# A change to a kernel

A Trainium2 kernel in Tile. Each change is traced through the code before it is run; then its result is given, and at the end why.

## The inputs

From the reference program:

~~~python
D_MODEL = 1024
BATCH = 1
SEQ = 256
DEPTH = 2
DEC_BATCH = 8
DEC_SEQ = 4
PAST_LEN = 2048
PAGE_SIZE = 128
N_MIXERS = 2
N_GDN_LAYERS = (DEPTH + 1) // 2
N_SSM_LAYERS = DEPTH // 2
CONV_WIDTH = 4
EPS = 1e-6
GDN_QK_HEADS = 8
GDN_V_HEADS = 16
GDN_HEAD_DIM = 128
GDN_QK_DIM = GDN_QK_HEADS * GDN_HEAD_DIM
GDN_V_DIM = GDN_V_HEADS * GDN_HEAD_DIM
GDN_CONV_DIM = 2 * GDN_QK_DIM + GDN_V_DIM
GDN_PROJ = GDN_CONV_DIM + GDN_V_DIM + 2 * GDN_V_HEADS
GDN_CHUNK = 64
SSM_D_INNER = 2 * D_MODEL
SSM_HEAD_DIM = 64
SSM_HEADS = SSM_D_INNER // SSM_HEAD_DIM
SSM_GROUPS = 4
SSM_STATE = 128
SSM_CONV_DIM = SSM_D_INNER + 2 * SSM_GROUPS * SSM_STATE
SSM_PROJ = SSM_D_INNER + SSM_CONV_DIM + SSM_HEADS
SSM_CHUNK = 64
FFN_HIDDEN = ((-(-8 * D_MODEL // 3) + 255) // 256) * 256
kernel_name = "hybrid_gdn_ssd_adaln_decode_step"
~~~

The reference program's inputs, by name, type and shape:

~~~text
x_prompt: float32 [1, 256, 1024]
x_sample: float32 [8, 4, 1024]
c_prompt: float32 [1, 1024]
c_sample: float32 [8, 1024]
state_gdn: float32 [1, 8, 16, 128, 128]
state_gdn_conv: float32 [1, 8, 3, 4096]
state_ssm: float32 [1, 8, 32, 64, 128]
state_ssm_conv: float32 [1, 8, 3, 3072]
w_mod: float32 [2, 1024, 6144]
b_mod: float32 [2, 6144]
norm_mix: float32 [2, 1024]
norm_ffn: float32 [2, 1024]
norm_final: float32 [1024]
gdn_w_in: float32 [1, 1024, 6176]
gdn_conv_w: float32 [1, 4, 4096]
gdn_a_log: float32 [1, 16]
gdn_dt_bias: float32 [1, 16]
gdn_norm: float32 [1, 128]
gdn_w_out: float32 [1, 2048, 1024]
ssm_w_in: float32 [1, 1024, 5152]
ssm_conv_w: float32 [1, 4, 3072]
ssm_conv_b: float32 [1, 3072]
ssm_a_log: float32 [1, 32]
ssm_dt_bias: float32 [1, 32]
ssm_d: float32 [1, 32]
ssm_norm: float32 [1, 2048]
ssm_w_out: float32 [1, 2048, 1024]
ffn_w_gate_up: float32 [2, 1024, 5632]
ffn_w_down: float32 [2, 2816, 1024]
~~~

## The kernel

This version passes the check below. Parts that the changes do not touch are left out, as marked.

~~~python
from contextlib import ExitStack
import concourse.bass as bass
import concourse.tile as tile
from concourse import mybir
from concourse._compat import with_exitstack
F32 = mybir.dt.float32
F32R = mybir.dt.float32r
I32 = mybir.dt.int32
AF = mybir.ActivationFunctionType
ALU = mybir.AluOpType
ADD, SUB, MUL, MIN, MAX = ALU.add, ALU.subtract, ALU.mult, ALU.min, ALU.max
P = 128
NP_ = 256
NS = 32
NT = NP_ + NS
NB = 8
DM = 1024
KD = DM // P
FFN = 2816
KF = FFN // P
EPS = 1e-6
@with_exitstack
def tile_hybrid_step(ctx: ExitStack, tc: tile.TileContext, I, O, dbg=None, stop=None):
    nc = tc.nc
    V, S, G, T, SY = nc.vector, nc.scalar, nc.gpsimd, nc.tensor, nc.sync
    def dump(name, ap):
        if dbg is not None and name in dbg:
# ... lines 28 to 39 stand in the diff
        v = t[:shape[0], :n]
        if len(shape) == 3:
            v = v.rearrange("p (a b) -> p a b", a=shape[1])
        elif len(shape) == 4:
            v = v.rearrange("p (a b c) -> p a b c", a=shape[1], b=shape[2])
        return v
    def mm(out, lhsT, rhs, start=True, stop=True):
        T.matmul(out, lhsT=lhsT, rhs=rhs, start=start, stop=stop)
    def stt(out, a, s, b, o0, o1):
        V.scalar_tensor_tensor(out=out, in0=a, scalar=s, in1=b, op0=o0, op1=o1)
    def tt(out, a, b, op):
        V.tensor_tensor(out=out, in0=a, in1=b, op=op)
    def ts(out, a, s1, s2, o0, o1=ALU.bypass):
        V.tensor_scalar(out=out, in0=a, scalar1=s1, scalar2=s2, op0=o0, op1=o1)
    def act(out, a, f, bias=0.0, scale=1.0, accum=None):
        if accum is None:
            S.activation(out=out, in_=a, func=f, bias=bias, scale=scale)
        else:
            S.activation(out=out, in_=a, func=f, bias=bias, scale=scale, accum_out=accum)
    def cp(out, a):
        S.activation(out=out, in_=a, func=AF.Copy)
    ident = const.tile([P, P], F32, name="ident")
    ones = const.tile([P, P], F32, name="ones")
    triU = const.tile([P, P], F32, name="triU")
    mKQ = const.tile([P, 2, P], F32, name="mKQ")
    mS = const.tile([P, 2, P], F32, name="mS")
# ... lines 66 to 69 left out
        G.affine_select(out=ap, in_=ap, pattern=pattern, compare_op=op, fill=fill, base=base,
                        channel_multiplier=cm)
# ... lines 72 to 82 left out
    for m, b0, c0, c1 in ((mS[:, 0, :], -1, 1, -1), (mS[:, 1, :], 0, 1, -1), (lstS[:, :], -1, -1, 1)):
# ... lines 84 to 94 left out
    hh = const.tile([P, KD, NT], F32R, name="hh")
    hl = const.tile([P, KD, NT], F32R, name="hl")
    vT = [const.tile([P, P], F32, name=f"vT{i}") for i in range(4)]
    csT = const.tile([P, KD, 32], F32, name="csT")
    with tc.tile_pool(name="boot", bufs=1) as bp:
# ... lines 100 to 108 left out
        for i, n in enumerate((P, P, NS)):
            t = bp.tile([P, DM], F32, name=f"xt{i}")
            src = I["x_prompt"][0, i * P:(i + 1) * P, :] if i < 2 else I["x_sample"].rearrange("b t d -> (b t) d")
# ... lines 112 to 144 left out
    nwg = const.tile([P, 1], F32, name="nwg")
    V.tensor_copy(nwg, vT[3][:, 16:17])
    raw_i = [0]
    def raw_tile(name):
        return wp.tile([P, 1024], F32, tag="raw", name=name, bufs=4)
    def sqt(name):
        return wp.tile([P, NT], F32, tag="sq", name=name, bufs=3)
    def mod_steps(l, s, m):
# ... lines 153 to 163 left out
        pt = pm([P, 2, P], "pt")
# ... lines 165 to 175 left out
    def queue_mods(l, ss_):
        for s in ss_:
            todo.append(mod_steps(l, s, mod[l, s]))
    def fill(n=1):
        while n > 0 and todo:
            try:
                next(todo[0])
                n -= 1
            except StopIteration:
                todo.pop(0)
    def flush():
        while todo:
            fill(1)
# ... lines 189 to 195 stand in the diff
        def rstd(self):
            r = wp.tile([P, NT], F32, tag="rs", name="rs", bufs=1)
            act(r, self.ss, AF.Ln, bias=eps, scale=1.0 / DM)
            act(r, r, AF.Exp, scale=-0.5)
            return r
        def apply(self, A, B):
            r = self.rstd()
            t = sqt("hs")[:, 0:256].rearrange("p (k t) -> p k t", k=KD)
            t4 = t.rearrange("p k (b t) -> p k b t", t=4)
            xs = x[:, :, NP_:NT].rearrange("p k (b t) -> p k b t", t=4)
            bc = lambda a: a[:, :, 1:9].unsqueeze(3).to_broadcast([P, KD, NB, 4])
            tt(t4, xs, bc(A), MUL)
            tt(t, t, r[:, NP_:NT].unsqueeze(1).to_broadcast([P, KD, NS]), MUL)
# ... lines 209 to 216 left out
    def residual(k, ps, gt):
        stt(x[:, k, 0:NP_], ps[:, 0:NP_], gt[:, k, 0:1], x[:, k, 0:NP_], MUL, ADD)
        u = wp.tile([P, NS], F32, tag="ru", name="ru", bufs=2)
        tt(u.rearrange("p (b t) -> p b t", t=4), ps[:, NP_:NT].rearrange("p (b t) -> p b t", t=4),
           gt[:, k, 1:9].unsqueeze(2).to_broadcast([P, NB, 4]), MUL)
        tt(x[:, k, NP_:NT], x[:, k, NP_:NT], u, ADD)
    def dense_chunk(ps, W, c0, k0, nk, nK, xh, xl):
        r = raw_tile("rw")
        n = nk * 256
        SY.dma_start(r[:, :n].rearrange("p (k c) -> p k c", c=256),
                     W[k0 * P:(k0 + nk) * P, c0:c0 + 256].rearrange("(k p) c -> p k c", p=P))
        wh = wp.tile([P, 1024], F32R, tag="wh", name="wh", bufs=2)
        wl = wp.tile([P, 1024], F32R, tag="wl", name="wl", bufs=2)
        cp(wh[:, :n], r[:, :n])
        tt(wl[:, :n], r[:, :n], wh[:, :n].bitcast(F32), SUB)
        for m in range(2):
            for k in range(nk):
                o = k * 256 + m * P
                kk = k0 + k
# ... lines 236 to 253 stand in the diff
        rv = r[:, :KD * 32].rearrange("p (k c) -> p k c", c=32)
        SY.dma_start(rv, W[:, c0:c0 + 32].rearrange("(k p) c -> p k c", p=P))
        wh = wp.tile([P, 1024], F32R, tag="wh", name="wh32", bufs=2)
        wl = wp.tile([P, 1024], F32R, tag="wl", name="wl32", bufs=2)
        G.memset(wh.bitcast(F32), 0.0)
        G.memset(wl.bitcast(F32), 0.0)
        whv = wh.rearrange("p (k c) -> p k c", c=P)
        wlv = wl.rearrange("p (k c) -> p k c", c=P)
        cp(whv[:, :, 0:32], rv)
        tt(wlv[:, :, 0:32], rv, whv[:, :, 0:32].bitcast(F32), SUB)
        for k in range(KD):
            mm(ps, whv[:, k, :], xh[:, k, :], start=(k == 0), stop=False)
# ... lines 266 to 285 left out
        V.reciprocal(out=q, in_=q)
# ... lines 287 to 297 left out
    class Conv:
        def __init__(self, sp, cw, hist_src, nblk, out_p, out_s, bias):
            self.sp, self.cw, self.bias = sp, cw, bias
            self.hist_src, self.out_p, self.out_s = hist_src, out_p, out_s
            self.h = self.o = None
        def group(self, g):
            sp = self.sp
# ... lines 305 to 312 left out
        def block(self, ps, c):
            sp, cw = self.sp, self.cw
            if c % 4 == 0:
                self.group(c // 4)
            e = ext[ext_i[0] % 3]
            ext_i[0] += 1
            ev = e[:, 259:315].rearrange("p (b s) -> p b s", s=7)
            G.tensor_copy(ev[:, :, 0:3], self.h[:, c % 4, :].rearrange("p (b s) -> p b s", s=3))
            cp(e[:, 3:259], ps[:, 0:NP_])
            cp(ev[:, :, 3:7], ps[:, NP_:NT].rearrange("p (b t) -> p b t", t=4))
            G.tensor_copy(self.o[:, c % 4, :].rearrange("p (n s) -> p n s", s=3),
                          e[:, 256:319].rearrange("p (n s) -> p n s", s=7)[:, :, 0:3])
            a = sp.tile([P, 312], F32, tag="cva", name="cva", bufs=2)
            if self.bias:
                ts(a, e[:, 0:312], cw[:, 0, c:c + 1], cw[:, 4, c:c + 1], MUL, ADD)
            else:
                ts(a, e[:, 0:312], cw[:, 0, c:c + 1], None, MUL)
            for k in range(1, 4):
                stt(a, e[:, k:312 + k], cw[:, k, c:c + 1], a, MUL, ADD)
            if c % 4 == 3:
                po = pm([27, 512], "po")
                for k in range(4):
                    T.transpose(po[:, k * P:(k + 1) * P], self.o[:, k, :], ident)
                ot = sp.tile([27, 512], F32, tag="cot", name="cot", bufs=1)
                cp(ot, po)
                g = c // 4
                SY.dma_start(self.out_p[:, g * 512:(g + 1) * 512], ot[0:3])
                SY.dma_start(self.out_s[:, :, g * 512:(g + 1) * 512].rearrange("b s c -> (b s) c"), ot[3:27])
            return a
        @staticmethod
        def silu(a, out_p, out_s, split=False):
            src = a[:, 0:256]
            act(out_p, src.rearrange("p (c t) -> p c t", c=2) if split else src, AF.Silu)
            act(out_s.rearrange("p (b t) -> p b t", t=4), smp(a), AF.Silu)
    def smp(t):
        return t[:, 256:312].rearrange("p (b s) -> p b s", s=7)[:, :, 3:7]
    bteA = const.tile([P, 4], F32, name="bteA")
    elS = const.tile([P, 4, 4, NB], F32, name="elS")
# ... lines 351 to 367 stand in the diff
        S.dma_start(dtb, I["gdn_dt_bias"][0].partition_broadcast(P))
        S.dma_start(nea, I["gdn_a_log"][0].partition_broadcast(P))
        act(nea, nea, AF.Exp)
        ts(nea, nea, -1.0, None, MUL)
        p0s = ExitStack()
        p0 = p0s.enter_context(tc.tile_pool(name="gp0", bufs=1))
        pba = dense32(W, 6144, hh, hl)
        ba = p0.tile([32, 384], F32, name="ba")
        cp(ba[:, 0:NP_], pba[0:32, 0:NP_])
        cp(ba[:, NP_:384].rearrange("p (q t) -> p q t", q=4),
           pba[0:32, NP_:NT].unsqueeze(1).to_broadcast([32, 4, NS]))
# ... lines 379 to 391 left out
        nA = gp.tile([P, 4], F32, name="nA")
# ... lines 393 to 406 left out
        cumd = dram.tile([16, 256], F32, name="cumd")
# ... lines 408 to 421 left out
        nb = gp.tile([P, 2, 16], F32, name="nb")
# ... lines 423 to 428 left out
        ec = gp.tile([P, 2, 20], F32, name="ec")
# ... lines 430 to 432 left out
        cbs = gp.tile([P, 4, P], F32, name="cbs")
# ... lines 434 to 436 left out
        bte = gp.tile([P, 2, 16], F32, name="bte")
        el1 = gp.tile([P, 16], F32, name="el1")
        tt(bte, plast, cum, SUB)
        act(bte, bte, AF.Exp)
        tt(bte, bte, beta[:, 0:2, :], MUL)
        act(el1, plast[:, 1, :], AF.Exp)
        p0s.close()
        act(elS, cbs.rearrange("p i (q b t) -> p i q b t", q=4, t=4)[:, :, :, :, 3], AF.Exp)
        kqt = [pjt(F32, f"kq{j}") for j in range(8)]
        kq = lambda c, j, x: kqt[j][:, (2 * c + x) * P:(2 * c + x + 1) * P]
        KA = gp.tile([P, 2, P], F32, name="KA")
        ss = gp.tile([P, 2, 18], F32, name="ssq")
        rs = gp.tile([P, 18], F32, name="rs36")
        rq = gp.tile([P, 18], F32, name="rq")
# ... lines 451 to 473 stand in the diff
                Conv.silu(cv.block(ps[m], j), kqt[j][:, 0:512].rearrange("p (c y) -> p c y", y=P)[:, 1:4:2, :],
                          kqs[:, j // 4, 1, j % 4, :], split=True)
                for c in range(2):
                    T.transpose(pk[:, c, m, :], kq(c, j, 1), ident)
# ... lines 478 to 483 stand in the diff
            D = p1.tile([P, 32, 32], F32, name="D")
            for b in range(4):
                SY.dma_start(D[32 * b:32 * b + 32], cumq[b].partition_broadcast(32))
            for p_ in range(4):
                ps = dense(W, 1024 + p_ * 256, KD, hh, hl)
                pk = pm([P, 2, 2, P], "pkt")
                for m in range(2):
                    j = 2 * p_ + m
                    kf = sp.tile([P, 256], F32, tag="kf", name="kf")
                    Conv.silu(cv.block(ps[m], 8 + j), kf, ksr[:, j, :])
                    for c in range(2):
                        T.transpose(pk[:, c, m, :], kf[:, c * P:(c + 1) * P], ident)
                for m in range(2):
# ... lines 497 to 503 stand in the diff
                sumsq(0, 16 + r, pk[:, r, :])
            cp(KA, pk)
            ts(ss[:, 0], ss[:, 0], EPS, None, ADD)
            newton_rsqrt(gp, rs, ss[:, 0, :], 18, "n18")
            for c in range(2):
                tt(Kt[:, c], Kt[:, c], rs[:, 8 * c:8 * c + 8].unsqueeze(2).to_broadcast([P, 8, P]), MUL)
                for jg in range(2):
                    pk = pm([P, 4, P], "pkb")
                    for i in range(4):
                        T.transpose(pk[:, i, :], Kt[:, c, 4 * jg + i, :], ident)
                    for i in range(4):
                        cp(kq(c, 4 * jg + i, 0), pk[:, i, :])
            tt(KA, KA, rs[:, 16:18].unsqueeze(2).to_broadcast([P, 2, P]), MUL)
            pk = pm([P, 2, P], "pkc")
# ... lines 518 to 537 left out
            Lt = p1.tile([P, 32, 32], F32, name="Lt")
            X = p1.tile([P, 32, 32], F32, name="X")
            G.memset(X, 0.0)
            G.memset(X.rearrange("p i c -> p (i c)")[:, 0:1024:33], 1.0)
            V.transpose(out=Lt, in_=D.rearrange("p n i -> p i n"))
            for jj in range(31):
                n, w = 31 - jj, jj + 1
                tm = p1.tile([P, 256], F32, tag="ftm", name="ftm")
                tv = tm[:, 0:n * w].rearrange("p (i c) -> p i c", c=w)
                tt(tv, Lt[:, jj + 1:32, jj:jj + 1].to_broadcast([P, n, w]),
# ... lines 548 to 561 stand in the diff
            sumsq(1, 16 + r, pk[:, r, :])
        ts(ss[:, 1], ss[:, 1], EPS, None, ADD)
        newton_rsqrt(gp, rq, ss[:, 1, :], 18, "n18")
        ts(rq, rq, 128.0 ** -0.5, None, MUL)
        tt(rq2, rq, rq, MUL)
# ... lines 567 to 664 stand in the diff
                else:
# ... lines 666 to 688 stand in the diff
            f4 = lambda a: a.rearrange("p a b -> p (a b)")
# ... lines 690 to 750 stand in the diff
            newton_rsqrt(p2, rr, oss, 2, "n2")
# ... lines 752 to 785 stand in the diff
        fp = fst.enter_context(tc.tile_pool(name=f"ffn{l}", bufs=1))
        ah = fp.tile([P, KF, NT], F32R, name="ah")
        al = fp.tile([P, KF, NT], F32R, name="al")
        W, WD = I["ffn_w_gate_up"][l], I["ffn_w_down"][l]
        work = late(fst)
        for p_ in range(KF // 2):
            pg = dense(W, p_ * 256, KD, hh, hl)
            gs = []
            for m in range(2):
                t = fp.tile([P, NT], F32, tag="gs", name="gs", bufs=4)
                act(t, pg[m], AF.Silu)
                gs.append(t)
            pu = dense(W, FFN + p_ * 256, KD, hh, hl)
            for m in range(2):
                k = 2 * p_ + m
                t = gs[m]
                tt(t, t, pu[m], MUL)
                cp(ah[:, k, :], t)
                tt(al[:, k, :], t, ah[:, k, :].bitcast(F32), SUB)
            fill(2)
            for _ in range(2):
                next(work, None)
# ... lines 808 to 814 stand in the diff
        cp(h_, src)
        vw = vw or (lambda a: a)
        for o, (c_, m_) in zip(outs, coefs):
            u = lp.tile([P, n], F32, tag="pu", name=nm + "u", bufs=2)
            act(u, src, AF.Copy, scale=m_)
            stt(o, vw(h_.bitcast(F32)), c_, vw(u), MUL, ADD)
    def late_gdn(fst):
        lp = fst.enter_context(tc.tile_pool(name="lateg", bufs=1))
        kB = lp.tile([P, 8, P], F32, name="kB")
        for r in range(2):
            G.tensor_copy(kB[:, 4 * r:4 * r + 4, :].rearrange("p j (b s t) -> p (j b) s t", s=4, t=4),
                          kqs[:, r, 0].rearrange("p q (b t) -> p (q b) t", t=4).unsqueeze(2).to_broadcast([P, 32, 4, 4]))
        KB = [lp.tile([P, 8 * P], F32R, name=f"KB{v}") for v in range(2)]
        for h2 in range(2):
            pk = pm([P, 4, P], "lk")
# ... lines 830 to 837 left out
        for q in range(4):
            pd = pm([P, 512], "ld")
# ... lines 840 to 843 left out
        for b in range(NB):
            bq, v = b // 2, b % 2
            s = slice(32 * bq, 32 * bq + 32)
            for r in range(2):
                s0 = lp.tile([P, 1024], F32, tag="st", name="s0u", bufs=4)
# ... lines 849 to 861 left out
    def ssm(gt1, nrm):
        W = I["ssm_w_in"][0]
        gst = ExitStack()
        gp = gst.enter_context(tc.tile_pool(name="sp0", bufs=1))
        yh = gp.tile([P, 16, NT], F32R, name="yh")
        yl = gp.tile([P, 16, NT], F32R, name="yl")
# ... lines 868 to 911 left out
        cumd = dram.tile([32, 256], F32, name="scumd")
# ... lines 913 to 943 left out
        sp = sps.enter_context(tc.tile_pool(name="sp1", bufs=2))
        cv = Conv(sp, cws, I["state_ssm_conv"][0], 24, O[5][0, 0], O[9][0], True)
        BC = gp.tile([P, 8, NP_], F32, name="BC")
        Bt = gp.tile([P, 2, 4, P], F32, name="Bt")
        for p_ in range(4):
# ... lines 949 to 960 left out
        for g in range(4):
# ... lines 962 to 993 left out
            pn = None
            for pp in range(4):
                cb = sp.tile([P, 2, NP_], F32, tag="scb", name="scb")
                SY.dma_start(cb, cumd[8 * g + 2 * pp:8 * g + 2 * pp + 2, :].partition_broadcast(P))
                D = sp.tile([P, 2, 384], F32, tag="sD", name="sDm", bufs=3)
# ... lines 999 to 1018 left out
                if pp == 0:
                    pn = pm([P, NP_], "spn")
# ... lines 1021 to 1036 left out
            so = sp.tile([P, 4, P], F32, tag="so", name="so", bufs=1)
# ... lines 1038 to 1041 left out
        s2 = gst.enter_context(tc.tile_pool(name="sp2", bufs=1))
# ... lines 1043 to 1046 left out
        cbs = s2.tile([P, 8, P], F32, name="scbs")
# ... lines 1048 to 1058 left out
        kms = s2.tile([P, 1056], F32, name="skms")
# ... lines 1060 to 1063 left out
        for b in range(NB):
            for h2 in range(2):
# ... lines 1066 to 1068 left out
                for gi in range(2):
                    g = 2 * h2 + gi
                    pt = pm([P, 4, P], "pht")
# ... lines 1072 to 1081 left out
        py = pm([P, 512], "apy")
# ... lines 1083 to 1098 left out
        act(f2(sq), y1f, AF.Square)
        pn = pm([P, P], "apn")
        for pp in range(4):
            mm(pn, ones, sq[:, pp, :], start=(pp == 0), stop=(pp == 3))
        r = s2.tile([P, P], F32, name="ars")
        act(r, pn, AF.Ln, bias=eps, scale=1.0 / 512)
        act(r, r, AF.Exp, scale=-0.5)
        tt(y1, y1, kg(nwssm), MUL)
        y1k = y1.rearrange("p k g t -> p k (g t)")
        tt(y1k, y1k, r.unsqueeze(1).to_broadcast([P, 4, P]), MUL)
        yv = lambda a: a[:, :, NP_:NT].rearrange("p (g k) t -> p k g t", k=4)
        cp(yv(yh), y1)
# ... lines 1111 to 1117 stand in the diff
        bB = lp.tile([P, 4, P], F32, name="bB")
        G.tensor_copy(bB.rearrange("p j (b s t) -> p (j b) s t", s=4, t=4),
                      BCs[:, 0].rearrange("p q (b t) -> p (q b) t", t=4).unsqueeze(2).to_broadcast([P, 32, 4, 4]))
        pk = pm([P, 4, P], "lb")
        for i in range(4):
            T.transpose(pk[:, i, :], bB[:, i, :], ident)
        BB = lp.tile([P, 4, 2, P], F32R, name="BB")
        pattern(lp, pk.rearrange("p a b -> p (a b)"), [BB[:, :, v, :] for v in range(2)],
# ... lines 1126 to 1145 left out
                    t = lp.tile([P, 1024], F32, tag="st", name="h0u", bufs=4).rearrange("p (k n) -> p k n", k=8)
# ... lines 1147 to 1165 left out
    nrm = Norm()
# ... lines 1167 to 1175 left out
    gt1, sh2, sc2, gt2 = [mod[0, s] for s in (2, 3, 4, 5)]
    nrm = Norm()
# ... lines 1178 to 1189 left out
    with tc.tile_pool(name="boot2", bufs=1) as bp:
        pr = bp.tile([P, 3, P], F32, name="pr")
# ... lines 1192 to 1216 left out
    nrm = Norm()
    ffn(0, gt2, nrm, late_gdn)
    dump("x0", x)
    sh1, sc1, gt1, sh2, sc2, gt2 = mods1
# ... lines 1221 to 1224 left out
    nrm = Norm()
# ... lines 1226 to 1230 left out
    nrm = Norm()
    ffn(1, gt2, nrm, late_ssm)
    dump("x1", x)
    with tc.tile_pool(name="fin", bufs=1) as fp:
# ... lines 1235 to 1238 left out
        for i, n in enumerate((P, P, NS)):
            yt = fp.tile([P, DM], F32, name="yt", tag="yt", bufs=3)
            for g in range(2):
                p_ = pm([P, 4, P], "py")
# ... lines 1243 to 1256 left out
def kernel(**inputs):
# ... lines 1258 to 1263 left out
    arrays, I, O = {}, {}, []
# ... lines 1265 to 1267 left out
        I[name] = nc.dram_tensor(f"in_{name}_dram", a.shape, _mybir.dt.from_np(a.dtype), kind="ExternalInput").ap()
    for i, shape in enumerate(_OUTS):
        O.append(nc.dram_tensor(f"out_{i}_dram", shape, _mybir.dt.float32, kind="ExternalOutput").ap())
# ... lines 1271 to 1274 left out
~~~

## The check

Each version is built for the chip and then run in the instruction-level simulator with its race detector on. The run must end, and the outputs must be finite and agree with the reference within bounds. A version can fail by a data race, a semaphore race, a deadlock, NaN or inf, wrong values, a read of memory that it has not written, or a refusal by the build. The simulator fills memory that was never written with NaN and refuses most reads of bytes that still belong to an earlier tile. Tile gives a tile its slot at its first write; tiles of one tag take their slots in the order in which the code first writes them, while other ready work may be reordered; a deadlock over slots is found when the kernel is built.

## Change 1, to the kernel above

~~~diff
--- before.py
+++ after.py
@@ -28,12 +28,12 @@
             SY.dma_start(dbg[name], ap)
     const = ctx.enter_context(tc.tile_pool(name="const", bufs=1))
     wp = ctx.enter_context(tc.tile_pool(name="wp", bufs=1))
-    psd = ctx.enter_context(tc.tile_pool(name="psd", bufs=4, space=bass.MemoryType.PSUM))
-    psm = ctx.enter_context(tc.tile_pool(name="psm", bufs=3, space=bass.MemoryType.PSUM))
+    psd = ctx.enter_context(tc.tile_pool(name="psd", bufs=3, space=bass.MemoryType.PSUM))
+    psm = ctx.enter_context(tc.tile_pool(name="psm", bufs=2, space=bass.MemoryType.PSUM))
     pss = ctx.enter_context(tc.tile_pool(name="pss", bufs=1, space=bass.MemoryType.PSUM))
     dram = ctx.enter_context(tc.tile_pool(name="dram", bufs=1, space=bass.MemoryType.DRAM))
-    def pm(shape, name):
-        t = psm.tile([P, 512], F32, tag="m", name=name)
+    def pm(shape, name, tag="f"):
+        t = psm.tile([P, 512], F32, tag=tag, name=name)
         n = 1
         for s in shape[1:]:
             n *= s
@@ -189,7 +189,7 @@
     class Norm:
         def add(self, k):
             if k == 0:
-                self.ss = pm([P, NT], "ss")
+                self.ss = pm([P, NT], "ss", "m")
             sq = sqt("sq")
             act(sq, x[:, k, :], AF.Square)
             mm(self.ss, ones, sq, start=(k == 0), stop=(k == KD - 1))
@@ -236,18 +236,31 @@
                 mm(ps[m], wh[:, o:o + P], xh[:, kk, :], start=(kk == 0), stop=False)
                 mm(ps[m], wl[:, o:o + P], xh[:, kk, :], start=False, stop=False)
                 mm(ps[m], wh[:, o:o + P], xl[:, kk, :], start=False, stop=(kk == nK - 1))
+            yield
+    def dense_g(ps, W, c0, nK, xh, xl):
+        ps.extend(psd.tile([P, NT], F32, tag="d", name="pd") for _ in range(2))
+        for k0 in range(0, nK, 4):
+            yield from dense_chunk(ps, W, c0, k0, min(4, nK - k0), nK, xh, xl)
     def dense(W, c0, nK, xh, xl):
-        ps = [psd.tile([P, NT], F32, tag="d", name="pd") for _ in range(2)]
-        for k0 in range(0, nK, 4):
-            dense_chunk(ps, W, c0, k0, min(4, nK - k0), nK, xh, xl)
+        ps = []
+        for _ in dense_g(ps, W, c0, nK, xh, xl):
+            pass
         return ps
-    def dense2(W, c0, nK, xh, xl):
-        ps = [[psd.tile([P, NT], F32, tag="d", name="pd") for _ in range(2)] for _ in range(2)]
-        for k0 in range(0, nK, 4):
-            for p_ in range(2):
-                dense_chunk(ps[p_], W, c0 + 256 * p_, k0, min(4, nK - k0), nK, xh, xl)
-                if k0 + 4 >= nK:
-                    yield p_, ps[p_]
+    def weave(*work):
+        work = [(g, n) for g, n in work if g is not None]
+        top = max(n for _, n in work)
+        done = [0] * len(work)
+        for i in range(1, top + 1):
+            for w, (g, n) in enumerate(work):
+                while done[w] * top < i * n:
+                    done[w] += 1
+                    next(g, None)
+        for g, _ in work:
+            for _ in g:
+                pass
+    def chain_gens(*gens):
+        for g in gens:
+            yield from g
     def dense32(W, c0, xh, xl):
         ps = psd.tile([P, NT], F32, tag="d", name="pd")
         r = raw_tile("rw32")
@@ -351,17 +364,22 @@
     kqs = const.tile([P, 2, 2, 4, NS], F32, name="kqs")
     epA = const.tile([P, 2, 2, P], F32, name="epA")
     def out_proj(W, nK, xh, xl, gt, nrm):
-        for p2_ in range(2):
-            for p_, ps in dense2(W, p2_ * 512, nK, xh, xl):
-                for m in range(2):
-                    residual(4 * p2_ + 2 * p_ + m, ps[m], gt)
-                    nrm.add(4 * p2_ + 2 * p_ + m)
+        for h2 in range(2):
+            ps = [[psd.tile([P, NT], F32, tag="d", name="pd") for _ in range(2)],
+                  [psd.tile([P, NT], F32, tag="d", name="pd"), pm([P, NT], "pd4", "m")]]
+            for k0 in range(0, nK, 4):
+                for p_ in range(2):
+                    yield from dense_chunk(ps[p_], W, h2 * 512 + 256 * p_, k0, min(4, nK - k0), nK, xh, xl)
+                    if k0 + 4 >= nK:
+                        for m in range(2):
+                            residual(4 * h2 + 2 * p_ + m, ps[p_][m], gt)
+                            nrm.add(4 * h2 + 2 * p_ + m)
     def gdn(gt1, nrm):
         W = I["gdn_w_in"][0]
         gst = ExitStack()
         gp = gst.enter_context(tc.tile_pool(name="gp", bufs=1))
         sp = gst.enter_context(tc.tile_pool(name="gsp", bufs=2))
-        pj = gst.enter_context(tc.tile_pool(name="gpj", bufs=20))
+        pj = gst.enter_context(tc.tile_pool(name="gpj", bufs=16))
         pjt = lambda dt, n: pj.tile([P, 576], dt, tag="pj", name=n)
         dtb = gp.tile([P, 16], F32, name="dtb")
         nea = gp.tile([P, 16], F32, name="nea")
@@ -451,23 +469,30 @@
         rq2 = gp.tile([P, 18], F32, name="rq2")
         junk = sp.tile([P, P], F32, name="junk", bufs=1)
         Ydc = gp.tile([P, 32, 32], F32, name="Ydc")
+        Ync = gp.tile([P, 32, 32], F32, name="Ync")
+        yds = [gp.tile([P, 2, 2, P], F32, name=f"yds{i}") for i in range(1)]
+        for t in yds:
+            G.memset(t, 0.0)
+        KSQ = gp.tile([P, 2, 2, 2, P], F32, name="KSQ")
         vsr = gp.tile([P, 4, 4, NS], F32, name="vsr")
         zsm = gp.tile([P, 2, 2, 4, NS], F32, name="zsm")
-        kms = gp.tile([P, 1056], F32, name="kms")
-        G.memset(kms, 0.0)
         cv = Conv(sp, cwg, I["state_gdn_conv"][0], 32, O[3][0, 0], O[7][0], False)
         def sumsq(x, o, src):
             act(junk, src, AF.Square, accum=ss[:, x, o:o + 1])
+        zss, vts = {}, {}
         def z_pair(j):
             r, q = j // 4, j % 4
-            ps = dense(W, 4096 + j * 256, KD, hh, hl)
+            ps = []
+            yield from dense_g(ps, W, 4096 + j * 256, KD, hh, hl)
             zs = sp.tile([P, 2, 256], F32, tag="zs", name="zs", bufs=4)
             for e in range(2):
                 act(zs[:, e, :], ps[e][:, 0:NP_], AF.Silu)
                 act(zsm[:, r, e, q, :], ps[e][:, NP_:NT], AF.Silu)
-            return zs
+            zss[j] = zs
+            yield
         def q_pair(p_):
-            ps = dense(W, p_ * 256, KD, hh, hl)
+            ps = []
+            yield from dense_g(ps, W, p_ * 256, KD, hh, hl)
             pk = pm([P, 2, 2, P], "pqt")
             for m in range(2):
                 j = 2 * p_ + m
@@ -478,6 +503,40 @@
             for m in range(2):
                 for c in range(2):
                     sumsq(1, 8 * c + 2 * p_ + m, pk[:, c, m, :])
+            yield
+        def v_pair(j):
+            r, q = j // 4, j % 4
+            ps = []
+            yield from dense_g(ps, W, 2048 + j * 256, KD, hh, hl)
+            vf = []
+            for e in range(2):
+                vf.append(sp.tile([P, 256], F32, tag="kf", name="vf"))
+                Conv.silu(cv.block(ps[e], 16 + 2 * j + e), vf[e], vsr[:, 2 * r + e, q, :])
+                yield
+            pv_ = pm([P, 2, 2, P], "pvt")
+            for e in range(2):
+                for c in range(2):
+                    T.transpose(pv_[:, c, e, :], vf[e][:, c * P:(c + 1) * P], ident)
+            vts[j] = sp.tile([P, 2, 2, P], F32, tag="vt", name="vt", bufs=3)
+            cp(vts[j], pv_)
+            yield
+        def s0_products(r, kms):
+            for xx in range(2):
+                G.tensor_copy(kms[xx].rearrange("p (b y) -> p b y", y=132)[:, :, 0:128].rearrange(
+                    "p b (q t) -> p b q t", q=4)[:, :, :, 0:4],
+                    kqs[:, r, xx].rearrange("p q (b t) -> p b q t", t=4))
+            pa = pss.tile([P, 2, 256], F32, tag="s", name="spa")
+            for b in range(NB):
+                s0 = raw_tile("s0")
+                SY.dma_start(s0.rearrange("p (h v) -> p h v", h=8),
+                             I["state_gdn"][0, b, 8 * r:8 * r + 8].rearrange("h k v -> k h v"))
+                for xx in range(2):
+                    for q in range(4):
+                        mm(pa[32 * q:32 * q + 32, xx, :],
+                           kms[xx][:, b * P + 32 * q:b * P + 32 * q + 32], s0[:, 256 * q:256 * q + 256],
+                           start=(b == 0 and xx == 0), stop=(b == NB - 1 and xx == 1))
+                yield
+            cp(KSQ[:, r].rearrange("p x e v -> p x (e v)"), pa)
         with tc.tile_pool(name="gp1", bufs=1) as p1:
             Kt = p1.tile([P, 2, 8, P], F32, name="Kt")
             ksr = p1.tile([P, 8, NS], F32, name="ksr")
@@ -497,7 +556,7 @@
                     for c in range(2):
                         sumsq(0, 8 * c + 2 * p_ + m, pk[:, c, m, :])
                 cp(Kt[:, :, 2 * p_:2 * p_ + 2, :], pk)
-                fill(1)
+                fill(2)
             pk = pm([P, 2, P], "pks")
             for r in range(2):
                 T.transpose(pk[:, r, :], ksr[:, 4 * r:4 * r + 4, :].rearrange("p q t -> p (q t)"), ident)
@@ -548,14 +607,15 @@
                    X[:, jj:jj + 1, 0:w].to_broadcast([P, n, w]), MUL)
                 tt(X[:, jj + 1:32, 0:w], X[:, jj + 1:32, 0:w], tv, SUB)
             V.transpose(out=Ydc.rearrange("p n i -> p i n"), in_=X)
-        dump("Ydc", Ydc)
-        zss = {}
-        for j in range(4):
-            zss[j] = z_pair(j)
-            fill(4)
-        for p_ in range(4):
-            q_pair(p_)
-            fill(2)
+            V.transpose(out=Ync.rearrange("p n i -> p i n"), in_=X.rearrange("p i c -> p c i"))
+            kms = [p1.tile([P, 1056], F32, name=f"kms{xx}") for xx in range(2)]
+            for t in kms:
+                G.memset(t, 0.0)
+            for p_ in range(4):
+                for _ in q_pair(p_):
+                    pass
+            weave((chain_gens(*[z_pair(j) for j in range(4)], v_pair(0), v_pair(1)), 34),
+                  (chain_gens(s0_products(0, kms), s0_products(1, kms)), 16))
         pk = pm([P, 2, P], "pqs")
         for r in range(2):
             T.transpose(pk[:, r, :], kqs[:, r, 1].rearrange("p q t -> p (q t)"), ident)
@@ -567,98 +627,85 @@
         p2 = gst.enter_context(tc.tile_pool(name="gp2", bufs=2))
         ogt = {}
         def c1(n):
-            return p2.tile([P, 2, P], F32, tag="c1", name=n, bufs=10)
-        def chain(lz, r1):
-            def ap(v):
-                p = pm([P, 2, P], "pch")
-                for e in range(2):
-                    mm(p[:, e, :], lz[e], v[:, e, :])
-                return p
-            t = c1("ct")
-            cp(t, ap(r1))
-            s_ = c1("cs")
-            tt(s_, r1, ap(t), ADD)
-            ep = c1("ce")
-            tt(ep, s_, ap(s_), SUB)
-            return ep
-        def ydt(j):
-            t = pjt(F32, f"yd{j}")
-            G.memset(t[:, 0:512], 0.0)
-            tv = t[:, 0:512].rearrange("p (c e i) -> p c e i", c=2, e=2)
+            return p2.tile([P, 2, P], F32, tag="c1", name=n, bufs=3)
+        def fac(n):
+            return p2.tile([P, 2, 2, P], F32, tag=n, name=n)
+        def apply_n(lz, v, tag="f"):
+            p = pm([P, 2, P], "pch", tag)
+            for e in range(2):
+                mm(p[:, e, :], lz[e], v[:, e, :])
+            return p
+        pres = {}
+        def pre(j):
+            yd = yds[0]
             for b in range(4):
                 s = slice(32 * b, 32 * b + 32)
-                G.tensor_copy(tv[s, :, :, 32 * b:32 * b + 32],
+                G.tensor_copy(yd[s, :, :, 32 * b:32 * b + 32],
                               Ydc[s].rearrange("p (c h) i -> p c h i", c=2)[:, :, 2 * j:2 * j + 2, :])
-            return tv
-        def v_pair(j):
-            r, q = j // 4, j % 4
-            ps = dense(W, 2048 + j * 256, KD, hh, hl)
-            pv_ = pm([P, 2, 2, P], "pvt")
-            for e in range(2):
-                vf = sp.tile([P, 256], F32, tag="kf", name="vf")
-                Conv.silu(cv.block(ps[e], 16 + 2 * j + e), vf, vsr[:, 2 * r + e, q, :])
-                for c in range(2):
-                    T.transpose(pv_[:, c, e, :], vf[:, c * P:(c + 1) * P], ident)
-            vt = sp.tile([P, 2, 2, P], F32, tag="vt", name="vt")
-            cp(vt, pv_)
-            return vt
-        def NPm(pk, mask, bias, src):
-            GM = p2.tile([P, 2, P], F32, tag="GM", name="GM")
-            tt(GM, pk, mask, MUL)
-            D = p2.tile([P, 2, P], F32, tag="D", name="D2")
-            NP = p2.tile([P, 2, 2, P], F32, tag="NP", name="NP", bufs=3)
-            for e in range(2):
-                ts(D[:, e, :], src(e), bias(e), 0.0, ADD, MIN)
-            act(D, D, AF.Exp)
-            for e in range(2):
-                tt(NP[:, e], D[:, e:e + 1, :].to_broadcast([P, 2, P]), GM, MUL)
-            return NP
-        def scan(j, vt, zs):
-            yd = ydt(j)
-            cb = p2.tile([P, 2, 256], F32, tag="cb", name="cb", bufs=1)
-            SY.dma_start(cb, cumd[2 * j:2 * j + 2, :].partition_broadcast(P))
-            oss = p2.tile([P, 2, 2], F32, tag="oss", name="oss")
-            pre = []
+            cb = p2.tile([P, 2, 2, P], F32, tag="cb", name="cb", bufs=1)
+            SY.dma_start(cb.rearrange("p e c i -> p e (c i)"), cumd[2 * j:2 * j + 2, :].partition_broadcast(P))
+            for c in range(2):
+                for e in range(2):
+                    ts(cb[:, e, c, :], cb[:, e, c, :], nb[:, c, 2 * j + e:2 * j + e + 1], 0.0, ADD, MIN)
+            act(cb, cb, AF.Exp)
+            PP, U, Kd = fac("PP"), fac("U"), fac("Kd")
+            pres[j] = (PP, U, Kd)
             for c in range(2):
                 pk = pm([P, 2, P], "pkk")
                 mm(pk, kq(c, j, 0), kqt[j][:, 2 * c * P:(2 * c + 2) * P])
-                NP = NPm(pk, mKQ, lambda e: nb[:, c, 2 * j + e:2 * j + e + 1],
-                         lambda e: cb[:, e, c * P:(c + 1) * P])
-                pn = pm([P, 3, P], "pn")
+                yield
+                GM = p2.tile([P, 2, P], F32, tag="GM", name="GM")
+                tt(GM, pk, mKQ, MUL)
+                NN = p2.tile([P, 2, P], F32, tag="NN", name="NN")
+                gx = lambda x: GM[:, x:x + 1, :].to_broadcast([P, 2, P])
+                tt(NN, cb[:, :, c, :], gx(0), MUL)
+                tt(PP[:, c], cb[:, :, c, :], gx(1), MUL)
+                pt = pm([P, P], "pkt2")
+                T.transpose(pt, kq(c, j, 0), ident)
                 for e in range(2):
-                    T.transpose(pn[:, e, :], NP[:, e, 0, :], ident)
-                T.transpose(pn[:, 2, :], kq(c, j, 0), ident)
-                NoT = p2.tile([P, 3, P], F32, tag="NoT", name="NoT")
-                cp(NoT, pn)
+                    h = 2 * j + e
+                    act(Kd[:, c, e, :], pt, AF.Copy, scale=bte[:, c, h:h + 1])
                 pz = pm([P, 2, P], "pz")
                 for e in range(2):
-                    mm(pz[:, e, :], NoT[:, e, :], yd[:, c, e, :])
-                Zl = p2.tile([P, 2, P], F32, tag="Zl", name="Zl", bufs=3)
-                cp(Zl, pz)
-                pre.append((NP, Zl, NoT))
-            os_ = []
-            S1 = None
+                    for b in range(4):
+                        s = slice(32 * b, 32 * b + 32)
+                        mm(pz[:, e, s], NN[s, e, :], Ync[s, 16 * c + 2 * j + e, :])
+                yield
+                NY = p2.tile([P, 2, P], F32, tag="NY", name="NY")
+                cp(NY, pz)
+                lz = [NY[:, e, :] for e in range(2)]
+                p = apply_n(lz, yd[:, c])
+                yield
+                t = c1("ct")
+                cp(t, p)
+                p = apply_n(lz, t)
+                yield
+                t2 = c1("cs")
+                tt(t2, yd[:, c], p, ADD)
+                p = apply_n(lz, t2)
+                yield
+                tt(U[:, c], t2, p, SUB)
+                yield
+        def scan(j):
+            vt, zs = vts.pop(j), zss.pop(j)
+            PP, U, Kd = pres.pop(j)
+            hs_ = lambda a, c, e: a[:, c, 2 * j + e:2 * j + e + 1]
+            oss = p2.tile([P, 2, 2], F32, tag="oss", name="oss")
+            o = p2.tile([P, 2, 2, P], F32, tag="o", name="o")
+            two = lambda n, l, v: apply_n([l[:, 0, :], l[:, 1, :]], v, "m")
             for c in range(2):
-                NP, Zl, NoT = pre[c]
-                if c == 0:
-                    R = vt[:, 0]
-                else:
-                    pq = pm([P, 2, 2, P], "pkq")
-                    mm(pq[:, 0], kq(1, j, 0), S1)
-                    R = c1("R")
+                if c == 1:
+                    pq = pm([P, 2, P], "pkq", "m")
+                    mm(pq, kq(1, j, 0), S1)
+                    yield
                     for e in range(2):
-                        stt(R[:, e, :], pq[:, 0, e, :], ec[:, 1, 2 * j + e:2 * j + e + 1], vt[:, 1, e, :], MUL, ADD)
-                pr = pm([P, 2, P], "pr")
-                for e in range(2):
-                    mm(pr[:, e, :], yd[:, c, e, :], R[:, e, :])
-                r1 = c1("r1")
-                cp(r1, pr)
-                ep = chain([Zl[:, 0, :], Zl[:, 1, :]], r1)
-                dd = c1("dd")
-                for e in range(2):
-                    ts(dd[:, e, :], ep[:, e, :], bte[:, c, 2 * j + e:2 * j + e + 1], None, MUL)
-                pS = pm([P, 2, P], "pS")
-                mm(pS, NoT[:, 2, :], dd)
+                        stt(vt[:, 1, e, :], pq[:, e, :], hs_(ec, 1, e), vt[:, 1, e, :], MUL, ADD)
+                p = two("pe", U[:, c], vt[:, c])
+                yield
+                ep = p2.tile([P, 2, P], F32, tag="ep", name="ep")
+                cp(ep, p)
+                pS = two("pS", Kd[:, c], ep)
+                yield
                 Sn = p2.tile([P, 2, P], F32, tag="S", name="Sn")
                 if c == 0:
                     cp(Sn, pS)
@@ -666,23 +713,22 @@
                     for e in range(2):
                         stt(Sn[:, e, :], S1[:, e, :], el1[:, 2 * j + e:2 * j + e + 1], pS[:, e, :], MUL, ADD)
                     SY.dma_start(O[2][0, 0, 2 * j:2 * j + 2].rearrange("h k v -> k h v"), Sn)
-                o = p2.tile([P, 2, P], F32, tag="o", name="o", bufs=5)
-                po = pm([P, 2, P], "po2")
+                    pq2 = pm([P, 2, P], "pq2", "m")
+                    mm(pq2, kq(1, j, 1), S1)
+                    yield
+                    qo = p2.tile([P, 2, P], F32, tag="qo", name="qo", bufs=1)
+                    for e in range(2):
+                        act(qo[:, e, :], pq2[:, e, :], AF.Copy, scale=hs_(ec, 0, e))
+                po = two("po2", PP[:, c], ep)
+                yield
+                if c == 0:
+                    cp(o[:, c], po)
+                else:
+                    tt(o[:, c], po, qo, ADD)
                 for e in range(2):
-                    mm(po[:, e, :], NP[:, e, 1, :], ep[:, e, :])
-                if c == 0:
-                    cp(o, po)
-                else:
-                    pq2 = pm([P, 2, P], "pq2")
-                    mm(pq2, kq(1, j, 1), S1)
-                    qo = c1("qo")
-                    for e in range(2):
-                        act(qo[:, e, :], pq2[:, e, :], AF.Copy, scale=ec[:, 0, 2 * j + e:2 * j + e + 1])
-                    tt(o, po, qo, ADD)
-                os_.append(o)
-                for e in range(2):
-                    act(junk, o[:, e, :], AF.Square, accum=oss[:, c, e:e + 1])
+                    act(junk, o[:, c, e, :], AF.Square, accum=oss[:, c, e:e + 1])
                 S1 = Sn
+                yield
             rr = p2.tile([P, 2, 2], F32, tag="rr", name="rr")
             rsel = lambda a: a[:, j:16:8].unsqueeze(2).to_broadcast([P, 2, 2])
             tt(oss, oss, rsel(rq2), MUL)
@@ -690,61 +736,66 @@
             ts(f4(oss), f4(oss), 1.0 / P, EPS, MUL, ADD)
             newton_rsqrt(p2, f4(rr), f4(oss), 4, "n4")
             tt(rr, rr, rsel(rq), MUL)
-            pO = pm([P, 2, 2, P], "pO")
             for c in range(2):
                 for e in range(2):
-                    ts(os_[c][:, e, :], os_[c][:, e, :], rr[:, c, e:e + 1], None, MUL)
-                    T.transpose(pO[:, e, c, :], os_[c][:, e, :], ident)
-            og = p2.tile([P, 2, 256], F32, tag="og", name="og", bufs=1)
-            stt(og.rearrange("p e t -> p (e t)"), pO.rearrange("p e c t -> p (e c t)"), nwg,
+                    ts(o[:, c, e, :], o[:, c, e, :], rr[:, c, e:e + 1], None, MUL)
+            yield
+            pO = pm([P, 2, 2, P], "pO", "m")
+            for c in range(2):
+                for e in range(2):
+                    T.transpose(pO[:, e, c, :], o[:, c, e, :], ident)
+            yield
+            stt(zs.rearrange("p e t -> p (e t)"), pO.rearrange("p e c t -> p (e c t)"), nwg,
                 zs.rearrange("p e t -> p (e t)"), MUL, MUL)
             oh = pjt(F32R, f"ogh{j}").rearrange("p (e t) -> p e t", e=2)
             ol = pjt(F32R, f"ogl{j}").rearrange("p (e t) -> p e t", e=2)
-            cp(oh[:, :, 0:NP_], og)
-            tt(ol[:, :, 0:NP_], og, oh[:, :, 0:NP_].bitcast(F32), SUB)
+            cp(oh[:, :, 0:NP_], zs)
+            tt(ol[:, :, 0:NP_], zs, oh[:, :, 0:NP_].bitcast(F32), SUB)
             ogt[j] = (oh, ol)
+            yield
         def sample(r):
             pk = pm([P, 2, P], "spk")
             mm(pk, kqs[:, r, 0].rearrange("p q t -> p (q t)"), kqs[:, r].rearrange("p x q t -> p (x q t)"))
-            NP = NPm(pk, mS, lambda e: nA[:, 2 * r + e:2 * r + e + 1], lambda e: cbs[:, 2 * r + e, :])
+            yield
+            GM = p2.tile([P, 2, P], F32, tag="GM", name="GMs")
+            tt(GM, pk, mS, MUL)
+            cb = cbs[:, 2 * r:2 * r + 2, :]
+            for e in range(2):
+                ts(cb[:, e, :], cb[:, e, :], nA[:, 2 * r + e:2 * r + e + 1], 0.0, ADD, MIN)
+            act(cb, cb, AF.Exp)
+            NN = p2.tile([P, 2, P], F32, tag="NN", name="NNs")
+            gx = lambda x: GM[:, x:x + 1, :].to_broadcast([P, 2, P])
+            tt(NN, cb, gx(0), MUL)
+            tt(cb, cb, gx(1), MUL)
             pv_ = pm([P, 2, P], "spv")
             for e in range(2):
                 T.transpose(pv_[:, e, :], vsr[:, 2 * r + e].rearrange("p q t -> p (q t)"), ident)
+            yield
+            R, qo = KSQ[:, r, 0], KSQ[:, r, 1]
             Vs = c1("Vs")
             cp(Vs, pv_)
-            for xx in range(2):
-                G.tensor_copy(kms.rearrange("p (b y) -> p b y", y=132)[:, :, 0:128].rearrange(
-                    "p b (q t) -> p b q t", q=4)[:, :, :, 0:4],
-                    kqs[:, r, xx].rearrange("p q (b t) -> p b q t", t=4))
-                pa = pm([P, 2, P], "spa")
-                for b in range(NB):
-                    s0 = raw_tile("s0")
-                    SY.dma_start(s0.rearrange("p (h v) -> p h v", h=8),
-                                 I["state_gdn"][0, b, 8 * r:8 * r + 8].rearrange("h k v -> k h v"))
-                    for q in range(4):
-                        mm(pa[32 * q:32 * q + 32].rearrange("p e v -> p (e v)"),
-                           kms[:, b * P + 32 * q:b * P + 32 * q + 32], s0[:, 256 * q:256 * q + 256],
-                           start=(b == 0), stop=(b == NB - 1))
-                if xx == 0:
-                    R = c1("sR")
-                    for e in range(2):
-                        i = 16 + 2 * r + e
-                        stt(R[:, e, :], pa[:, e, :], ec[:, 1, i:i + 1], Vs[:, e, :], MUL, ADD)
-                else:
-                    qo = c1("sqo")
-                    for e in range(2):
-                        i = 16 + 2 * r + e
-                        act(qo[:, e, :], pa[:, e, :], AF.Copy, scale=ec[:, 0, i:i + 1])
-            ep = chain([NP[:, 0, 0, :], NP[:, 1, 0, :]], R)
-            V.tensor_copy(epA[:, r], ep)
-            po = pm([P, 2, P], "spo")
             for e in range(2):
-                mm(po[:, e, :], NP[:, e, 1, :], ep[:, e, :])
-            o = p2.tile([P, 2, P], F32, tag="o", name="so", bufs=5)
-            tt(o, po, qo, ADD)
+                i = 16 + 2 * r + e
+                stt(R[:, e, :], R[:, e, :], ec[:, 1, i:i + 1], Vs[:, e, :], MUL, ADD)
+                ts(qo[:, e, :], qo[:, e, :], ec[:, 0, i:i + 1], None, MUL)
+            lz = [NN[:, e, :] for e in range(2)]
+            p = apply_n(lz, R)
+            yield
+            t = c1("st")
+            cp(t, p)
+            p = apply_n(lz, t)
+            yield
+            t2 = c1("ss")
+            tt(t2, R, p, ADD)
+            p = apply_n(lz, t2)
+            yield
+            tt(epA[:, r], t2, p, SUB)
+            po = apply_n([cb[:, e, :] for e in range(2)], epA[:, r])
+            yield
+            tt(qo, po, qo, ADD)
             oss = p2.tile([P, 2], F32, tag="soss", name="soss")
             for e in range(2):
-                act(junk, o[:, e, :], AF.Square, accum=oss[:, e:e + 1])
+                act(junk, qo[:, e, :], AF.Square, accum=oss[:, e:e + 1])
             ts(oss, oss, rq2[:, 16 + r:17 + r], 1.0 / P, MUL, MUL)
             ts(oss, oss, EPS, None, ADD)
             rr = p2.tile([P, 2], F32, tag="srr", name="srr")
@@ -752,34 +803,54 @@
             ts(rr, rr, rq[:, 16 + r:17 + r], None, MUL)
             pO = pm([P, 2, P], "spO")
             for e in range(2):
-                ts(o[:, e, :], o[:, e, :], rr[:, e:e + 1], None, MUL)
-                T.transpose(pO[:, e, :], o[:, e, :], ident)
-            og = p2.tile([P, 2, 4, NS], F32, tag="sog", name="sog", bufs=1)
-            stt(og.rearrange("p e q t -> p (e q t)"), pO.rearrange("p e t -> p (e t)"), nwg,
-                zsm[:, r].rearrange("p e q t -> p (e q t)"), MUL, MUL)
-            for q in range(4):
+                ts(qo[:, e, :], qo[:, e, :], rr[:, e:e + 1], None, MUL)
+                T.transpose(pO[:, e, :], qo[:, e, :], ident)
+            yield
+            zv = zsm[:, r].rearrange("p e q t -> p (e q t)")
+            stt(zv, pO.rearrange("p e t -> p (e t)"), nwg, zv, MUL, MUL)
+            yield
+        def sample_out(r, qs):
+            for q in qs:
                 oh, ol = ogt[4 * r + q]
-                cp(oh[:, :, NP_:NT], og[:, :, q, :])
-                tt(ol[:, :, NP_:NT], og[:, :, q, :], oh[:, :, NP_:NT].bitcast(F32), SUB)
+                og = zsm[:, r, :, q, :]
+                cp(oh[:, :, NP_:NT], og)
+                tt(ol[:, :, NP_:NT], og, oh[:, :, NP_:NT].bitcast(F32), SUB)
+            yield
+        def seq(*g):
+            return chain_gens(*g)
+        def mods(n):
+            for _ in range(n):
+                fill(1)
+                yield
+        class OV:
+            def __init__(self, i):
+                self.i = i
+            def __getitem__(self, k):
+                return ogt[k[1] // 2][self.i][:, k[1] % 2, :]
+        proj = out_proj(I["gdn_w_out"][0], 16, OV(0), OV(1), gt1, nrm)
+        def some(g, n):
+            for _ in range(n):
+                next(g)
+                yield
+        run = lambda g: [None for _ in g]
+        run(pre(0))
+        fills = [(seq(v_pair(2), mods(8), v_pair(3)), 22),
+                 (seq(v_pair(4), z_pair(4), mods(4)), 16),
+                 (seq(v_pair(5), z_pair(5), mods(4)), 16),
+                 (seq(v_pair(6), mods(2), z_pair(6)), 14),
+                 (seq(sample(0), v_pair(7), mods(2), sample_out(0, range(4))), 21),
+                 (seq(z_pair(7), some(proj, 8), mods(4)), 17),
+                 (seq(sample(1), mods(4), sample_out(1, range(2))), 14),
+                 (seq(some(proj, 4), mods(8), sample_out(1, range(2, 3))), 13)]
         for j in range(8):
-            vt = v_pair(j)
-            if j >= 4:
-                zss[j] = z_pair(j)
-            fill(2)
-            scan(j, vt, zss.pop(j))
-            if j % 4 == 3:
-                sample(j // 4)
+            weave((scan(j), 14), (pre(j + 1) if j < 7 else None, 13), fills[j])
+        run(sample_out(1, range(3, 4)))
         if dbg is not None and "ogh" in dbg:
             for j in range(8):
                 SY.dma_start(dbg["ogh"][:, 2 * j:2 * j + 2], ogt[j][0].bitcast(F32))
                 SY.dma_start(dbg["ogl"][:, 2 * j:2 * j + 2], ogt[j][1].bitcast(F32))
         flush()
-        class OV:
-            def __init__(self, i):
-                self.i = i
-            def __getitem__(self, k):
-                return ogt[k[1] // 2][self.i][:, k[1] % 2, :]
-        out_proj(I["gdn_w_out"][0], 16, OV(0), OV(1), gt1, nrm)
+        run(proj)
         gst.close()
     def ffn(l, gt2, nrm, late):
         fst = ExitStack()
@@ -808,7 +879,8 @@
         flush()
         for _ in work:
             pass
-        out_proj(WD, KF, ah, al, gt2, nrm)
+        for _ in out_proj(WD, KF, ah, al, gt2, nrm):
+            pass
         fst.close()
     def pattern(lp, src, outs, coefs, n, nm, vw=None):
         h_ = lp.tile([P, n], F32R, tag="ph", name=nm + "h", bufs=2)
@@ -1111,7 +1183,8 @@
         tt(yv(yl), y1, yv(yh).bitcast(F32), SUB)
         dump("yh", yh.bitcast(F32)); dump("yl", yl.bitcast(F32))
         flush()
-        out_proj(I["ssm_w_out"][0], 16, yh, yl, gt1, nrm)
+        for _ in out_proj(I["ssm_w_out"][0], 16, yh, yl, gt1, nrm):
+            pass
         gst.close()
     def late_ssm(fst):
         lp = fst.enter_context(tc.tile_pool(name="lates", bufs=1))
~~~

### Trace

1. The hunks, in order.
- Pools: `psd` goes from 4 to 3 banks and `psm` from 3 to 2 slots per tag. `pm` gains tag "f" (default) beside "m". `pss` stays at 1.
- `Norm.add`: `ss` stays on tag "m".
- `dense_chunk` becomes a generator. `dense_g`, `weave` and `chain_gens` are new, and `dense2` is gone.
- `out_proj` is a generator with four accumulators: three of tag "d" and `pd4` of tag "m".
- `gpj` goes from 20 to 16 slots.
- New tiles `Ync`, `yds`, `KSQ`. `kms` becomes two tiles in `gp1`. `z_pair`, `q_pair` and `v_pair` are generators, and `vt` has 3 slots.
- `s0_products` accumulates in `pss` tag "s" and copies to `KSQ`.
- The old `scan` splits into `pre` and `scan`. `scan` uses tag "m", `pre` and `sample` use "f", and `c1` has 3 slots.
- The `fills` table weaves scans, dense work, `mods` and `some(proj, n)`.
- `ffn` and `ssm` drain the `out_proj` generator.

2. PSUM banks. Every `pm` tile is [P, 512] fp32, 2 KiB, one bank. The count is 3 ("d") + 2 ("f") + 2 ("m") + 1 = 8, against 8 banks. This holds if `pss` carries one tag. Its other uses are left out. The `tag="s"` is not new in any hunk of existing code, so a second tag is not shown.

3. `pa` in `s0_products`. It is [P, 2, 256] fp32, 2 KiB, one bank. For each quadrant q the start flag is set only at `b == 0 and xx == 0`. The Trainium skill, "PSUM — Partial Sum Buffer", states that `first_mm` clears bits over the bank on the written quadrants only, and that a later group on disjoint columns finds its bits clear and overwrites. The xx=1 group uses columns 256 to 511, so it overwrites at b=0 and adds at b=1..7. `kqs[:, r, 1]` is written by `q_pair`, which now runs before the weave. `cp(KSQ[:, r]...)` writes `KSQ` before `sample(r)` reads it. The `start=` line closes this.

4. `out_proj` drained alone, as in `ffn`. At h2=0 the three "d" tiles and `pd4` are live. `ss` is first written at `nrm.add(0)` and takes the second "m" slot. At h2=1 the new `pd4` waits for the old one, which `residual(3, ...)` releases. Tag "m" never needs more than `ss` plus one `pd4`, so 2 slots suffice there.

5. Does `gpj` fit in 16? `kqt` holds 8 tiles and `oh`/`ol` add 2 per scan, 16 in all. `kqt[j]` is last read in `scan(j)` at `mm(pq2, kq(1, j, 1), S1)`, before `oh` is written. After scan j the live count is (7−j) + 2(j+1) = j + 9, which is 16 at j=7. It fits exactly.

6. What does `some(proj, 8)` at j=5 do? The first `next(g)` creates all four h2=0 accumulators. `dense_chunk` yields once per m, so the trips are:
- trips 1 and 2: k0=0, p_=0, first writes of `ps[0][0]` and `ps[0][1]` ("d").
- trip 3: k0=0, p_=1, first write of `ps[1][0]` ("d").
- trip 4: first write of `pd4` ("m").
- trips 5 to 8: k0=4, the same tiles.
K blocks 0..7 read `ogt[0..3]`. Their sample columns come from `sample_out(0, range(4))` at j=4: `sample(0)` 8 trips, `v_pair(7)` 7, `mods` 2, one more, 18 of 21. The operands exist.

7. How long are those slots held? The four tiles are released only by `residual`, at `k0 + 4 >= nK`, that is k0=12, inside `run(proj)` after scan 7. All three "d" slots are held from j=5 to the end of `gdn`. Does any later work need "d"? `z_pair(7)` precedes `some(proj, 8)` in the same `seq`, and its `act(zs...)` readers release both tiles. The "zs" slot for j=7 follows z3's, released in scan 3. At j=6 and j=7 the fills are `sample`, `mods`, `sample_out` and `some(proj, 4)`. `sample` uses "f" only. `mod_steps` shows `pm([P, 2, P], "pt")`, tag "f". Its other lines are left out, so a "d" tile there is not shown.

8. With `pd4` held, tag "m" has one free slot for scans 5, 6 and 7. The sequence per c=1 is `pq`, `p`, `pS`, `pq2`, `po`, then `pO`. Their readers:
- `pq` is read by `stt(vt[:, 1, e, :], ...)` before `p` is written.
- `p` is read by `cp(ep, p)` before `pS`.
- `pS` is read by `stt(Sn...)` before `pq2`.
- `pq2` is read by `act(qo...)` before `po`.
- `po` is read by `tt(o[:, c], po, qo, ADD)` before `pO`.
Each tile's reader is traced before the next "m" write, so one slot serves the chain. `ss` first appears at k0=12, after `pO` of scan 7 has been read.

9. `some(proj, 4)` at j=7 covers k0=8 and reads `ogt[4]`, `ogt[5]`. Both were set by scans 4 and 5, and `sample_out(1, range(2))` at j=6 fills their columns `NP_:NT`. `ogt[6]` is filled at j=7 and `ogt[7]` by the final `run`, both before k0=12. No unwritten read arises.

10. Does tag "f" survive the weave with 2 slots? Each tile of `pre` and `sample` is written before a `yield` and read just after it, so each generator holds one across a yield. In `pre`, `pt` is read by `act(Kd...)` before `pz` is written. `v_pair` reads `pv_` before its last yield, and `po` in `Conv.block` is read at once. At j=4 and j=6 `pre` and `sample` together hold two. A new tile can take the slot whose reader was already traced, once that reader has finished. `mods` follows `sample` in `seq`, so at most `pre` and one other hold slots. In `q_pair`, `pk` plus the `po` of block 3 or 7 makes two.

11. SBUF tags under weaving. For "c1" (3 slots): `t` is dead after its matmuls and `t2` lives across one yield, one per generator. For "NN" (2): one each for `pre` and `sample`. For "vt" (3): `v_pair(3)` at j=0 needs vt0 released. `scan(0)` has 12 trips of 14 and its last `vt` read is trip 5. `v_pair(3)` ends at fill trip 22. For "zs" (4): z4 is written at j=1, after scan 0. The single `yd` is rewritten by `pre(j+1)` after `pre(j)` drained, and Tile orders that write.

12. The new matmul `mm(pz[:, e, s], NN[s, e, :], Ync[s, ...])` has K=32 at partitions 32b, so four row tiles, b=0..3. Each writes 128 partitions and 32 fp32 columns of the one tile `pz`, 1 KiB in one bank. With e=0,1 that makes 8 matmuls back to back, with no data dependence between them. The PSUM page states that different row tiles may not access one bank at the same time, that software must synchronise them, and that error 1004 was measured at 4 or more fp32 columns. Tile gives two TensorE instructions queue order only. The Trainium skill, "TensorE: Matmul & The Clock Gate", states that matmuls on distinct row groups run concurrently, starting about 4 ns apart. No line between b=0 and b=1 orders them, and all four quadrants of the bank are shared. This is a bank conflict, first met in `run(pre(0))`.

13. Weighing. The slot counts close for "d", "m", "f" and "pj", subject to the unseen lines of `mod_steps` and `pss`. A build deadlock or space refusal would come earlier but is not shown by printed lines. The conflict in step 12 is in the printed code on every schedule, so the check is expected to stop at the `pz` matmuls of `pre(0)` with a PSUM bank conflict.

Verdict before the run: it fails with a data race (chance of passing: 30 in 100).

### Result

The version failed with a data race.

~~~text
PsumBankConflict: PSUM bank conflict (core 0): PE WRITE(pz_2369) and the earlier PE WRITE(pz_2369) both use PSUM bank 4, partitions 0-31, and nothing orders them: the earlier instruction is PE instruction #1148 and engine PE is only synchronized with PE instructions through #1121. PSUM collision: two Tensor Engine matmuls from different row tiles (stationary operands at SBUF partitions 0 and 32, tiling mode 32x128) write the same PSUM bank quadrant (partitions 0-127 and 0-127) without ordering. The PE array runs different row tiles of one tiling mode concurrently; on trn2 this is NRT error 1004 (PSUM_COLLISION) at 4 or more fp32 columns per matmul and silently wrong sums at 1-2 columns.
Prior Instruction I-2370 :  PE Matmult wait:S[DVE_49]>=314 out=[dt.float32@pz_2369_set:[[512, 128], [1, 32]]] in=[dt.float32@Ync_568_set:[[1024, 32], [1, 32]], dt.float32@NN_2362_set:[[256, 32], [1, 128]]] start_tensor_calc=True stop_tensor_calc=True tile_size=(32, 128) tile_position=(0, 0) 
Current Instruction I-2371 :  PE Matmult out=[dt.float32@pz_2369_set+32:[[512, 128], [1, 32]]] in=[dt.float32@Ync_568_set+32768:[[1024, 32], [1, 32]], dt.float32@NN_2362_set+8192:[[256, 32], [1, 128]]] start_tensor_calc=True stop_tensor_calc=True tile_size=(32, 128) tile_position=(32, 0) 
~~~

## Trying a fix

Step 12 found this fault: I-2370 and I-2371 are its b=0 and b=1 matmuls into `pz_2369`, bank 4, at row tiles 0 and 32. A full-height product with block-diagonal `Ync` needs one row tile; `yd`, already zero elsewhere, can hold those blocks first.

~~~diff
--- before.py
+++ after.py
@@ -642,5 +642,5 @@
                 s = slice(32 * b, 32 * b + 32)
                 G.tensor_copy(yd[s, :, :, 32 * b:32 * b + 32],
-                              Ydc[s].rearrange("p (c h) i -> p c h i", c=2)[:, :, 2 * j:2 * j + 2, :])
+                              Ync[s].rearrange("p (c h) i -> p c h i", c=2)[:, :, 2 * j:2 * j + 2, :])
             cb = p2.tile([P, 2, 2, P], F32, tag="cb", name="cb", bufs=1)
             SY.dma_start(cb.rearrange("p e c i -> p e (c i)"), cumd[2 * j:2 * j + 2, :].partition_broadcast(P))
@@ -668,7 +668,9 @@
                 pz = pm([P, 2, P], "pz")
                 for e in range(2):
-                    for b in range(4):
-                        s = slice(32 * b, 32 * b + 32)
-                        mm(pz[:, e, s], NN[s, e, :], Ync[s, 16 * c + 2 * j + e, :])
+                    mm(pz[:, e, :], NN[:, e, :], yd[:, c, e, :])
+                for b in range(4):
+                    s = slice(32 * b, 32 * b + 32)
+                    G.tensor_copy(yd[s, c, :, 32 * b:32 * b + 32],
+                                  Ydc[s, 16 * c + 2 * j:16 * c + 2 * j + 2, :])
                 yield
                 NY = p2.tile([P, 2, P], F32, tag="NY", name="NY")
~~~

Each `pz` matmul now spans all 128 partitions, so queue order suffices; zeros outside the diagonal blocks keep the product. Tile orders the `Ydc` copies after the `pz` reads and before `apply_n(lz, yd[:, c])`. No tile is added, so space and PSUM counts stay. The remaining risk is a fault later in the woven scans or `sample`, hidden by the early stop; the traced slot counts make passing more likely. Chance of passing: 75 in 100.

The patched version passed the check.

The pass confirms that contracting over all 128 partitions removes the collision, and that the later code hid no second fault that this check finds; the patched version was not run on a chip. This cures the fault. It gives up the 32-row products, and sharing `yd` makes the `Ydc` copies wait for the `pz` reads. A second zeroed tile for the `Ync` blocks would spare that wait, at the price of space.

## Why change 1 failed

The deciding rule, from the Trainium skill, "PSUM — Partial Sum Buffer", is that matmuls of different row tiles of one tiling mode may not write one bank and quadrant at once, even on disjoint columns, unless software orders them. A chip would meet the same fault: the page gives error 1004 at 4 or more fp32 columns per matmul, and each of these matmuls writes 32. Before the change, `mm(pz[:, e, :], NoT[:, e, :], yd[:, c, e, :])` used all 128 rows, so no second row tile could run beside it.

The trace in hindsight. Step 12 decided it and named the real cause. Step 11 miscounts `scan(0)`. It has 13 trips, not 12: four for c=0, six for c=1 and three after the loop. Its last read of `vt`, in `two("pe", U[:, c], vt[:, c])` at c=1, falls in trip 6, not trip 5. The conclusion stands, because that read is still traced well before `v_pair(3)` writes its `vt` tile at fill trip 22.

Step 2 (other uses of `pss`) and step 7 (a "d" tile in `mod_steps`) rested on left-out lines. The first run already had a finished build behind it, which excludes a deadlock over slots, and the patched version, with the same tiles, passed to the end. That settles both doubts and bears out the slot conclusions of steps 4, 5, 8, 10 and 11.

To carry over. When a change slices both matmul operands to blocks of fewer than 128 partitions that start in different row tiles, check whether their outputs share a PSUM bank and quadrant: such writes can collide even on disjoint columns unless software orders them, and TensorE queue order alone does not separate them.
